# A change to a kernel

A Trainium2 kernel in Tile. Each change is traced through the code before it is run; then its result is given, and at the end why.

## The inputs

From the reference program:

~~~python
D_MODEL = 1024
BATCH = 1
SEQ = 512
DEPTH = 1
N_META = 16
EPS = 1e-6
DA_HEADS = 4
DA_HEAD_DIM = 64
DA_V_DIM = 2 * DA_HEAD_DIM
DA_WIDTH = DA_HEADS * DA_V_DIM
ROPE_THETA = 500000.0
ROPE_DIM = DA_HEAD_DIM // 4
Q_BLOCK = 128
GLA_HEADS = 4
GLA_DK = 64
GLA_DV = 128
GLA_WIDTH = GLA_HEADS * GLA_DV
GLA_GATE_RANK = 16
GLA_TAU = 16.0
GLA_CHUNK = 64
MIX_WIDTH = DA_WIDTH + GLA_WIDTH
IN_SIZES = (DA_HEADS * 2 * DA_HEAD_DIM, DA_HEADS * 2 * DA_HEAD_DIM, DA_WIDTH, GLA_HEADS * GLA_DK, GLA_HEADS * GLA_DK, GLA_WIDTH, GLA_WIDTH, GLA_GATE_RANK, GLA_GATE_RANK)
IN_WIDTH = sum(IN_SIZES)
PEER_HEADS = 8
PEER_NKEYS = 128
PEER_EXPERTS = PEER_NKEYS * PEER_NKEYS
PEER_KEY_DIM = 128
PEER_TOPK = 16
PEER_BLOCK = 256
GRID_W = 64
CTX_LEN = 256
D_FOURIER = 256
FOURIER_GROUPS = 4
D_CONV = 256
CONV_WIDTH = 31
N_NA_HEADS = 8
NA_HEAD_DIM = 64
D_NA = N_NA_HEADS * NA_HEAD_DIM
WIN_ROWS = 8
WIN_COLS = 16
QKV_START = D_FOURIER + 2 * D_CONV
KV_START = QKV_START + D_NA
N_MOD = 6
def setup_inputs(seed=0):
    out = dict(first_inputs(seed))
    for name, value in second_inputs(seed + 1).items():
        if name != "x":
            out[name + "_2"] = value
    return out
def setup_inputs(seed=0):
    import zlib
    import numpy as np
    out = dict(_drawn_inputs(seed))
    spreads = {}
    factors = {'da_subln_w': 3.25,
     'gla_gate_b_f': 2.976,
     'gla_gate_b_b': 3.168,
     'gla_norm_w': 3.85,
     'final_norm_w': 2.989,
     'norm1_g_2': 3.514,
     'conv_dw_b_2': 24.358,
     'conv_norm_g_2': 18.743,
     'conv_norm_b_2': 43.986,
     'conv_pw_b_2': 39.244,
     'na_rpb_2': 8.0,
     'norm2_g_2': 3.369,
     'ln2_w': 2.859}
    for name, (base, spread) in spreads.items():
        noise = np.random.default_rng([zlib.crc32(name.encode()), seed]).standard_normal(out[name].shape)
        drawn = base * np.exp(spread * noise) if base else spread * noise
        out[name] = jnp.asarray(drawn.astype(out[name].dtype))
    for name, factor in factors.items():
        out[name] = (out[name] * factor).astype(out[name].dtype)
    return out
~~~

## The kernel

This version passes the check below. Parts that the changes do not touch are left out, as marked.

~~~python
from contextlib import ExitStack
import numpy as np
import concourse.bass as bass
import concourse.tile as tile
from concourse import mybir
F32 = mybir.dt.float32
F32R = mybir.dt.float32r
BF16 = mybir.dt.bfloat16
I32 = mybir.dt.int32
U32 = mybir.dt.uint32
AF = mybir.ActivationFunctionType
OP = mybir.AluOpType
AX = mybir.AxisListType
PSUM = bass.MemoryType.PSUM
DRAM = bass.MemoryType.DRAM
D = 1024
KT = 8
N = 512
META = 16
T = N + META
EPS = 1e-6
LN_EPS = 1e-5
# ... lines 23 to 27 left out
COFF = {}
_o = 0
for _n, _w in COLS:
    COFF[_n] = (_o, _w)
    _o += _w
NCOL = _o
# ... lines 34 to 48 left out
    dq, dk, dv, gq, gk, gv, gr, zf, zb = np.split(w, np.cumsum([512, 512, 512, 256, 256, 512, 512, 16])[:8], axis=1)
    qk = np.concatenate([np.concatenate([gq[:, h * 64:h * 64 + 64], gk[:, h * 64:h * 64 + 64]], 1) for h in range(4)], 1)
    o['w1t'] = _ktile(np.concatenate([dq, dk, qk, gr], 1), 128)
    o['w1z'] = _ktile(np.concatenate([zf, zb], 1), 32)[0]
    o['w1v'] = np.concatenate([_ktile(dv, 512), _ktile(gv, 512)], 0).reshape(2, 128, 4, 1024).transpose(0, 2, 1, 3).copy()
    g2 = np.zeros((128, 4, 128), np.float32)
# ... lines 55 to 60 left out
    def col(v):
        return v.reshape(-1, 128).T
    gb = np.concatenate([i['gla_gate_b_f'][0].reshape(4, 64).T, i['gla_gate_b_b'][0].reshape(4, 64).T], 0)
    cols = dict(ln1=col(i['ln1_w'][0]), subln=col(i['da_subln_w'][0]), glanorm=col(i['gla_norm_w'][0]), gateb=gb,
                ln2=col(i['ln2_w'][0]), fin1=col(i['final_norm_w']), n1g=col(i['norm1_g_2'][0]),
                n2g=col(i['norm2_g_2'][0]), fin2=col(i['final_norm_g_2']), adab=col(i['ada_b_2'][0]),
                dwb=col(i['conv_dw_b_2'][0]), cng=col(i['conv_norm_g_2'][0]), cnb=col(i['conv_norm_b_2'][0]),
                pwb=col(i['conv_pw_b_2'][0]),
                dw=np.concatenate([i['conv_dw_w_2'][0][:, :128].T, i['conv_dw_w_2'][0][:, 128:].T], 1),
# ... lines 70 to 95 left out
    hf = np.zeros((128, 3), np.float32)
# ... lines 97 to 149 left out
def program(tc, a, dbg=None):
    dbg = dbg or {}
    nc = tc.nc
    V, S, PE, G = nc.vector, nc.scalar, nc.tensor, nc.gpsimd
    top = ExitStack()
    const = top.enter_context(tc.tile_pool(name="const", bufs=1))
    def dump(name, ap):
        if name in dbg:
            nc.sync.dma_start(dbg[name], ap)
    ident = const.tile([128, 128], F32, name="ident")
    nc.sync.dma_start(ident, a['ident'])
    cols = const.tile([128, NCOL], F32, name="cols")
    nc.sync.dma_start(cols, a['cols'])
    ones = const.tile([128, 128], F32, name="ones")
    V.memset(ones, 1.0)
    half = const.tile([128, 3], F32, name="half")
    nc.sync.dma_start(half, a['half'])
    biases = {}
    def cconst(v):
        if v not in biases:
            t = const.tile([128, 1], F32, name=f"c{len(biases)}")
            V.memset(t, v)
            biases[v] = t
        return biases[v]
    def col(name, k=0):
        o = COFF[name][0] + k
        return cols[:, o:o + 1]
    def mm3(out, lhs, rhs, first, last):
        PE.matmul(out, lhs[0], rhs[0], start=first, stop=False)
        PE.matmul(out, lhs[0], rhs[1], start=False, stop=False)
        PE.matmul(out, lhs[1], rhs[0], start=False, stop=last)
# ... lines 181 to 185 left out
    def split(hi, lo, raw):
        S.copy(hi, raw)
        V.tensor_sub(lo, raw, hi.bitcast(F32))
    def wsplit(pool, src, n=1024, bufs=4, tag="w", rbufs=3):
        raw = pool.tile([128, n], F32, name=tag + "raw", bufs=rbufs)
        nc.sync.dma_start(raw, src)
        hi = pool.tile([128, n], F32R, name=tag + "hi", bufs=bufs)
        lo = pool.tile([128, n], F32R, name=tag + "lo", bufs=bufs)
        split(hi, lo, raw)
        return hi, lo
    def rstd_of(pool, ps, n, feat, eps, tag="rs", bufs=1):
        y = pool.tile([128, n], F32, name=tag + "y", bufs=bufs)
        b = pool.tile([128, n], F32, name=tag + "b", bufs=bufs)
        S.activation(y, ps, AF.Ln, bias=cconst(eps), scale=1.0 / feat)
        S.activation(y, y, AF.Exp, scale=-0.5)
        V.tensor_mul(b, y, y)
        V.scalar_tensor_tensor(b, ps, eps * feat, b, op0=OP.add, op1=OP.mult)
        V.tensor_scalar(b, b, -0.5 / feat, 1.5, op0=OP.mult, op1=OP.add)
# ... lines 204 to 217 stand in the diff
    W2 = ap1.tile([128, 4, N], F32, name="W2")
    km = ap1.tile([128, 4, META], F32, name="km")
# ... lines 220 to 258 stand in the diff
                for k in range(KT):
                    w_ = (wh[:, k * 128:k * 128 + 128], wl[:, k * 128:k * 128 + 128])
                    for hf in range(2):
                        sl = slice(hf * 264, hf * 264 + 264)
                        mm3(p[:, hf, :264], w_, (xh[:, k, sl], xl[:, k, sl]), k == 0, k == KT - 1)
            else:
                p = psB()
# ... lines 266 to 275 stand in the diff
                S.activation(w1v[:, 0:264], p[:, 0, :264], AF.Copy, scale=half[:, 2:3])
                S.activation(w1v[:, 264:512], p[:, 1, :248], AF.Copy, scale=half[:, 2:3])
                w2v = W2[:, h]
                V.tensor_copy(w2v[0:64, 0:264], p[64:128, 0, :264])
                V.tensor_copy(w2v[0:64, 264:512], p[64:128, 1, :248])
                V.tensor_copy(km[0:64, h], p[64:128, 1, 248:264])
# ... lines 282 to 287 stand in the diff
            for k in range(KT):
                w_ = (wh[:, k * 32:k * 32 + 32], wl[:, k * 32:k * 32 + 32])
# ... lines 290 to 426 stand in the diff
            for h in range(2):
                p = psB()
                for b in range(4):
# ... lines 430 to 449 stand in the diff
                        for b in range(4):
                            sl = slice(b * 128, b * 128 + 128)
                            PE.matmul(p[:, sl], XK[:, h, sl], X[:, h, sl], start=True, stop=True)
                        p4 = p.rearrange("p (a b) -> p a b", a=4)
# ... lines 454 to 460 left out
                    elif s == 128:
                        p = psB()
                        for j in range(4):
                            i = j ^ 1
                            PE.matmul(p[:, j * 128:j * 128 + 128], XK[:, h, j * 128:j * 128 + 128],
                                      X[:, h, i * 128:i * 128 + 128], start=True, stop=True)
                        for j in range(4):
# ... lines 468 to 487 stand in the diff
            V.tensor_copy(sm[0:64, :, 0:META - 1], LG[0:64, hs, N + 1:T])
            d = 1
            while d < META:
                s2 = gp.tile([128, 2, META], F32, name="sm2", bufs=2)
                V.tensor_copy(s2, sm)
                V.tensor_add(sm[:, :, 0:META - d], s2[:, :, 0:META - d], s2[:, :, d:META])
                d *= 2
            S.activation(sm, sm, AF.Exp, scale=1.0 / 16)
            V.tensor_mul(sm, sm, km[:, hs])
            X = gp.tile([128, 2, N], F32, name="X", bufs=2)
# ... lines 498 to 519 stand in the diff
        PE.matmul(pn, ones, sq, start=k == 0, stop=k == KT - 1)
    hp_ = top.enter_context(tc.tile_pool(name="h", bufs=1, side="right"))
    h1 = hp_.tile([128, KT, N], F32, name="h1")
    hnp = ExitStack()
    hpool = hnp.enter_context(tc.tile_pool(name="hn", bufs=1, side="right"))
# ... lines 525 to 533 stand in the diff
            p = psB()
            for k in range(KT):
# ... lines 536 to 542 stand in the diff
            split(hn[0][:, k], hn[1][:, k], xp[:, k])
        for g in range(2):
            p = psB()
# ... lines 546 to 559 stand in the diff
    gnat = up.tile([128, 128], F32, name="gnat")
    iota = rp.tile([128, 128], F32, name="iota")
    nc.sync.dma_start(iota, a['iota'])
    ts = rp.tile([128, 4, 16, 16], F32, name="ts")
    ti = rp.tile([128, 4, 16, 16], U32, name="ti")
    with ExitStack() as es:
        wp = es.enter_context(tc.tile_pool(name="wq", bufs=1))
        skey = wp.tile([128, 16, 128], F32, name="skey")
        nc.sync.dma_start(skey, a['skey'])
        for j in range(16):
            wh, wl = wsplit(wp, a['peerq'][j], bufs=2)
# ... lines 571 to 591 left out
    def route(nt):
# ... lines 593 to 596 left out
        t1 = ts[:, nt, 1:16:2]
# ... lines 598 to 620 left out
        V.tensor_tensor(ab[1], bits[2], bits[3], op=OP.subtract)
        V.scalar_tensor_tensor(ab[1], bp2, 64.0, ab[1], op0=OP.is_lt, op1=OP.mult)
        V.tensor_tensor(ab[1], ab[1], bits[3], op=OP.add)
# ... lines 624 to 635 left out
        V.tensor_tensor(g, bs, bs[:, :, 0:1].to_broadcast([128, 8, 16]), op=OP.subtract)
        S.activation(g, g, AF.Exp)
        z = rp.tile([128, 8], F32, name="gz")
        V.reduce_sum(z, g, AX.X)
# ... lines 640 to 645 stand in the diff
        for j, t in enumerate((i1, i2, g)):
            PE.transpose(p[:, j * 128:j * 128 + 128], t, ident)
        trt = rp.tile([128, 3, 128], F32, name="trt", bufs=2)
        S.copy(trt, p[:, :384].rearrange("p (a b) -> p a b", a=3))
        neg = rp.tile([128, 2, 128], F32, name="neg", bufs=2)
        S.mul(neg, trt[:, 0:3:2], -1.0)
        for n0 in range(0, 128, 64):
            gs = rp.tile([128, 128, 64], F32, name="gs", bufs=2)
            for n1 in range(0, 64, 8):
                oa = rp.tile([128, 8, 128], F32, name="oa", bufs=2)
                ob = rp.tile([128, 8, 128], F32, name="ob", bufs=3)
                m = n0 + n1
                V.tensor_tensor(oa, iota[:, None, :].to_broadcast([128, 8, 128]),
# ... lines 659 to 665 stand in the diff
                        V.tensor_scalar(ob[:, q], iota, trt[:, 0, n:n + 1], trt[:, 2, n:n + 1], op0=OP.is_equal,
                                        op1=OP.mult)
                for q0 in range(0, 8, 4):
                    p = psR.tile([128, 512], F32, name="pg", bufs=4)
# ... lines 670 to 672 left out
            for q in range(0, 128, 32):
                nc.sync.dma_start(gd[q:q + 32, :, nt * 128 + n0:nt * 128 + n0 + 64].rearrange("a b n -> b a n"),
                                  gs[:, q:q + 32])
    for nt in range(3):
        spread(nt)
    i1, i2, g = route(3)
# ... lines 679 to 685 stand in the diff
    def prep_u(i):
        if i < 128:
            us[i] = wsplit(up, a['ut'][i], bufs=2, tag="u")
    def upass(i):
        wh, wl = us.pop(i)
# ... lines 691 to 706 left out
    vp = pe.enter_context(tc.tile_pool(name="vp", bufs=1))
    po = [[psO.tile([128, 512], F32, name=f"po{n}{d}") for d in range(2)] for n in range(3)]
    def prep_v(i):
# ... lines 710 to 713 left out
        wh, wl = wsplit(vp, a['v'][i * 128:i * 128 + 128], bufs=2, tag="v")
# ... lines 715 to 724 left out
    def vpass(i):
        wh, wl, ch, cl = vs.pop(i)
# ... lines 727 to 735 left out
        r = vp.tile([128, D], F32, name="gr", bufs=3)
        G.indirect_dma_start(r, None, src, bass.IndirectOffsetOnAxis(ap=idx[:, j:j + 1], axis=0))
        return r
    def gather_u(j):
        r = gath(a['u'], j)
        V.tensor_tensor_reduce(out=junk, in0=r, in1=hnat, scale=1.0, scalar=0.0, op0=OP.mult, op1=OP.add,
                               accum_out=aact[:, j:j + 1])
# ... lines 743 to 749 left out
    def gathers():
# ... lines 751 to 755 left out
        for j in range(128):
            gather_v(j)
            yield
    with tc.manual_schedule(engines={nc.vector.engine}):
# ... lines 760 to 772 stand in the diff
            if i >= NG - 1 and i < 127:
                upass(i + 1)
                prep_v(i + 1)
            vpass(i)
        for _ in gth:
            pass
    V.tensor_add(acc[0], acc[0], acc[1])
    for n in range(4):
        if n < 3:
            o = vp.tile([128, D], F32, name="gr", bufs=3)
# ... lines 783 to 786 left out
        for g in range(2):
            p = psU.tile([128, 512], F32, name="pu")
            for k in range(4):
                kk = 4 * g + k
# ... lines 791 to 795 left out
    dump('h2', h1)
    b2 = ExitStack()
    psx = ExitStack()
    ps = psx.enter_context(tc.tile_pool(name="ps2", bufs=1, space=PSUM))
# ... lines 800 to 826 stand in the diff
    V.tensor_add(mod, mod, cols[:, ab:ab + 48])
    V.tensor_add(modc, modc, cols[:, ab:ab + 16])
    scl = cp.tile([128, 3, KT], F32, name="scl")
    for j, (m, g) in enumerate(((mod[:, 8:16], 'n1g'), (modc[:, 8:16], 'n1g'), (mod[:, 32:40], 'n2g'))):
        o = COFF[g][0]
        V.scalar_tensor_tensor(scl[:, j], m, 1.0, cols[:, o:o + 8], op0=OP.add, op1=OP.mult)
    def modulated(pool, src, n, sc_, sh, hi, lo):
        pn = psB()
        for k in range(KT):
            norm_sum(pool, src[:, k], k, pn[:, :n])
        rs = rstd_of(pool, pn[:, :n], n, D, EPS)
# ... lines 838 to 842 left out
    with ExitStack() as es:
        fp = es.enter_context(tc.tile_pool(name="fin1", bufs=1))
        pn = psB()
        for k in range(KT):
            norm_sum(fp, h1[:, k], k, pn)
        rs = rstd_of(fp, pn, N, D, EPS)
# ... lines 849 to 852 left out
    np_ = nst.enter_context(tc.tile_pool(name="na", bufs=1))
    qz = np_.tile([128, 8, N], F32, name="qz")
# ... lines 855 to 865 left out
    with ExitStack() as es:
        lp = es.enter_context(tc.tile_pool(name="lat", bufs=1, side="right"))
        wp = es.enter_context(tc.tile_pool(name="w2", bufs=1, side="right"))
# ... lines 869 to 877 left out
        for j in (4, 5, 6, 7, 8, 9, 10, 11, 2, 3, 0, 1):
# ... lines 879 to 882 left out
            if j < 2:
                pv = p.rearrange("p (c r) -> p r c", r=8)
# ... lines 885 to 898 left out
        ws = [wsplit(wp, a['w2v'][c]) for c in range(4)]
# ... lines 900 to 915 left out
        ws = [wsplit(wp, a['w2u'][c]) for c in range(2)]
# ... lines 917 to 926 left out
    mixp = mp.enter_context(tc.tile_pool(name="mix2", bufs=1, side="right"))
    mix = [mixp.tile([128, KT, N], F32R, name=f"mx{j}") for j in range(2)]
    pc_ = "p (r c) -> p c r"
    with ExitStack() as es:
        vp = es.enter_context(tc.tile_pool(name="conv", bufs=1, side="right"))
# ... lines 932 to 949 left out
        rs = rstd_of(vp, p, N, 256, LN_EPS, tag="cr")
# ... lines 951 to 962 left out
        fp = es.enter_context(tc.tile_pool(name="fou", bufs=1, side="right"))
# ... lines 964 to 988 left out
        ap_ = es.enter_context(tc.tile_pool(name="natt", bufs=1, side="right"))
# ... lines 990 to 993 left out
            bias = ap_.tile([128, 256], F32, name="bias", bufs=4)
# ... lines 995 to 1030 left out
        with tc.tile_pool(name="dbgp", bufs=1) as dbp:
# ... lines 1032 to 1036 left out
        wp = es.enter_context(tc.tile_pool(name="wo2", bufs=1, side="right"))
# ... lines 1038 to 1046 left out
    with ExitStack() as es:
        lp = es.enter_context(tc.tile_pool(name="ml", bufs=1, side="right"))
        with ExitStack() as e2:
            hp2 = e2.enter_context(tc.tile_pool(name="ml1", bufs=1, side="right"))
# ... lines 1051 to 1055 left out
            sq = lp.tile([128, 32, N], F32, name="sq")
# ... lines 1057 to 1122 left out
~~~

## The check

Each version is built for the chip and then run in the instruction-level simulator with its race detector on. The run must end, and the outputs must be finite and agree with the reference within bounds. A version can fail by a data race, a semaphore race, a deadlock, NaN or inf, wrong values, a read of memory that it has not written, or a refusal by the build. The simulator fills memory that was never written with NaN and refuses most reads of bytes that still belong to an earlier tile. Tile gives a tile its slot at its first write; tiles of one tag take their slots in the order in which the code first writes them, while other ready work may be reordered; a deadlock over slots is found when the kernel is built.

## Change 1, to the kernel above

~~~diff
--- before.py
+++ after.py
@@ -204,14 +204,17 @@
         V.tensor_mul(y, y, b)
         return y
     act1 = ExitStack()
-    ap1 = act1.enter_context(tc.tile_pool(name="act1", bufs=1))
-    ps = act1.enter_context(tc.tile_pool(name="ps1", bufs=1, space=PSUM))
+    ap1 = act1.enter_context(tc.tile_pool(name="act1", bufs=1, side="right"))
+    ps1 = ExitStack()
+    ps = ps1.enter_context(tc.tile_pool(name="ps1", bufs=1, space=PSUM))
+    dram = top.enter_context(tc.tile_pool(name="dram", bufs=1, space=DRAM))
+    md = dram.tile([2, 6144], F32, name="md")
     def psA():
         return ps.tile([128, 2, 512], F32, name="psA", bufs=2)
     def psB():
         return ps.tile([128, 512], F32, name="psB", bufs=4)
-    qraw = ap1.tile([128, 4, N], F32, name="qraw")
-    kraw = ap1.tile([128, 4, T], F32, name="kraw")
+    qz = ap1.tile([128, 4, 2, N], F32, name="qz")
+    kr = ap1.tile([128, 4, T], F32, name="kr")
     dv = ap1.tile([128, 5, 512], F32, name="dv")
     gv = ap1.tile([128, 5, 512], F32, name="gv")
     W1 = ap1.tile([128, 4, N], F32, name="W1")
@@ -220,39 +223,115 @@
     gr = ap1.tile([128, 4, N], F32, name="gr")
     LG = ap1.tile([128, 4, T], F32, name="LG")
     lam = ap1.tile([128, 1], F32, name="lam")
-    V.memset(dv[:, 4, :], 0.0)
-    V.memset(gv[:, 4, :], 0.0)
-    V.memset(km, 0.0)
     with ExitStack() as es:
-        xp = es.enter_context(tc.tile_pool(name="xn", bufs=1, side="right"))
-        wp = es.enter_context(tc.tile_pool(name="w1", bufs=2, side="right"))
-        xT = xp.tile([128, KT, T], F32, name="xT")
-        for k in range(0, KT, 2):
-            nc.sync.dma_start(xT[:, k:k + 2], a['xT'][:, k:k + 2])
-        lv = xp.tile([128, 4, 64], F32, name="lv")
-        G.dma_start(lv, bass.AP(tensor=a['lamv'].tensor, offset=a['lamv'].offset, ap=[[0, 128], [64, 4], [1, 64]]))
-        lp = xp.tile([128, 2, 64], F32, name="lp")
-        V.tensor_mul(lp, lv[:, 0:4:2], lv[:, 1:4:2])
-        ls = xp.tile([128, 2], F32, name="ls")
-        V.reduce_sum(ls, lp, AX.X)
-        S.activation(ls, ls, AF.Exp)
-        V.tensor_sub(lam, ls[:, 0:1], ls[:, 1:2])
-        V.tensor_scalar(lam, lam, 0.8 - 0.6, -1.0, op0=OP.add, op1=OP.mult)
-        pn = psA()
-        for k in range(KT):
-            sq = xp.tile([128, T], F32, name="sq", bufs=2)
-            S.activation(sq, xT[:, k], AF.Square)
-            for hf in range(2):
-                PE.matmul(pn[:, hf, :264], ones, sq[:, hf * 264:hf * 264 + 264], start=k == 0, stop=k == KT - 1)
-        rs = rstd_of(xp, pn[:, :, :264], T, D, EPS)
+        xp = es.enter_context(tc.tile_pool(name="xn", bufs=1))
+        wp = es.enter_context(tc.tile_pool(name="w1", bufs=2))
         xh = xp.tile([128, KT, T], F32R, name="xh")
         xl = xp.tile([128, KT, T], F32R, name="xl")
-        for k in range(KT):
-            t = xp.tile([128, T], F32, name="xr", bufs=2)
-            V.scalar_tensor_tensor(t, xT[:, k], col('ln1', k), rs, op0=OP.mult, op1=OP.mult)
-            split(xh[:, k], xl[:, k], t)
+        sil = xp.tile([128, KT, 2], F32, name="sil")
+        def ada_load(j, kk):
+            w = wp.tile([128, 2, 512], F32, name="aw", bufs=4)
+            nc.sync.dma_start(w, a['ada'][j, kk].rearrange("p (a b) -> p a b", a=2))
+            return w
+        def ada_row(j, p, n):
+            r = wp.tile([2, 512], F32, name="ar", bufs=2)
+            S.copy(r[:n], p[:n])
+            nc.sync.dma_start(md[0:n, j * 512:j * 512 + 512], r[:n])
+        with ExitStack() as e2:
+            xq = e2.enter_context(tc.tile_pool(name="x0", bufs=1))
+            xT = xq.tile([128, KT, T], F32, name="xT")
+            for k in range(0, KT, 2):
+                nc.sync.dma_start(xT[:, k:k + 2], a['xT'][:, k:k + 2])
+            for j, n in enumerate(('c', 'cctx')):
+                o = COFF[n][0]
+                S.activation(sil[:, :, j], cols[:, o:o + 8], AF.Silu)
+            V.memset(dv[:, 4, :], 0.0)
+            V.memset(gv[:, 4, :], 0.0)
+            V.memset(km, 0.0)
+            G.memset(qz[64:128, :, 0], 0.0)
+            G.memset(qz[0:64, :, 1], 0.0)
+            lv = xq.tile([128, 4, 64], F32, name="lv")
+            G.dma_start(lv, bass.AP(tensor=a['lamv'].tensor, offset=a['lamv'].offset, ap=[[0, 128], [64, 4], [1, 64]]))
+            lp = xq.tile([128, 2, 64], F32, name="lp")
+            V.tensor_mul(lp, lv[:, 0:4:2], lv[:, 1:4:2])
+            ls = xq.tile([128, 2], F32, name="ls")
+            V.reduce_sum(ls, lp, AX.X)
+            S.activation(ls, ls, AF.Exp)
+            V.tensor_sub(lam, ls[:, 0:1], ls[:, 1:2])
+            V.tensor_scalar(lam, lam, 0.8 - 0.6, -1.0, op0=OP.add, op1=OP.mult)
+            pn = psA()
+            for k in range(KT):
+                sq = xq.tile([128, T], F32, name="sq", bufs=2)
+                S.activation(sq, xT[:, k], AF.Square)
+                for hf in range(2):
+                    PE.matmul(pn[:, hf, :264], ones, sq[:, hf * 264:hf * 264 + 264], start=k == 0, stop=k == KT - 1)
+            for j in range(2):
+                p = psB()
+                for kk in range(4):
+                    w = ada_load(j, kk)
+                    for k2 in range(2):
+                        k = 2 * kk + k2
+                        PE.matmul(p[:2], sil[:, k], w[:, k2], start=k == 0, stop=k == KT - 1)
+                ada_row(j, p, 2)
+            rs = rstd_of(xq, pn[:, :, :264], T, D, EPS)
+            for k in range(KT):
+                t = xq.tile([128, T], F32, name="xr", bufs=2)
+                V.scalar_tensor_tensor(t, xT[:, k], col('ln1', k), rs, op0=OP.mult, op1=OP.mult)
+                split(xh[:, k], xl[:, k], t)
+        sp = es.enter_context(tc.tile_pool(name="s1", bufs=1))
+        rope = sp.tile([128, 2, T], F32, name="rope")
+        nc.sync.dma_start(rope, a['rope'])
+        ropeP = sp.tile([128, 128], F32, name="ropeP")
+        nc.sync.dma_start(ropeP, a['ropeP'])
+        g2 = sp.tile([128, 4, 128], F32, name="g2")
+        nc.sync.dma_start(g2, a['g2'])
+        def ada_steps():
+            for j in range(2, 12):
+                n = 2 if j < 4 else 1
+                accs = [sp.tile([128, 512], F32, name=f"aa{q}", bufs=2) for q in range(n)]
+                for kk in range(4):
+                    w = ada_load(j, kk)
+                    for k2 in range(2):
+                        k = 2 * kk + k2
+                        for q in range(n):
+                            if k == 0:
+                                V.tensor_scalar(accs[q], w[:, k2], sil[:, k, q:q + 1], None, op0=OP.mult)
+                            else:
+                                V.scalar_tensor_tensor(accs[q], w[:, k2], sil[:, k, q:q + 1], accs[q], op0=OP.mult,
+                                                       op1=OP.add)
+                    yield
+                for q in range(n):
+                    p = psB()
+                    PE.matmul(p[:2], ones[:, :2], accs[q], start=True, stop=True)
+                    r = wp.tile([2, 512], F32, name="ar", bufs=2)
+                    S.copy(r[:1], p[:1])
+                    nc.sync.dma_start(md[q:q + 1, j * 512:j * 512 + 512], r[:1])
+        ada = ada_steps()
+        def ada_go(n):
+            for _ in range(n):
+                next(ada, None)
+        def halves(ap):
+            return ap.rearrange("p (a b) -> p a b", a=2)
+        def rotate(raw, j):
+            if j < 4:
+                p = psB()
+                PE.matmul(p, ropeP, raw[:, :N], start=True, stop=True)
+                t1 = sp.tile([128, T], F32, name="t1", bufs=2)
+                V.tensor_mul(t1[:, :N], p, rope[:, 1, :N])
+                V.tensor_mul(raw[:, :N], raw[:, :N], rope[:, 0, :N])
+                V.tensor_add(qz[0:64, j, 0], t1[0:64, :N], raw[0:64, :N])
+                V.tensor_add(qz[64:128, j, 1], t1[64:128, :N], raw[64:128, :N])
+            else:
+                p = psA()
+                for hf in range(2):
+                    PE.matmul(p[:, hf, :264], ropeP, raw[:, hf * 264:hf * 264 + 264], start=True, stop=True)
+                t1 = sp.tile([128, T], F32, name="t1", bufs=2)
+                V.tensor_mul(halves(t1), p[:, :, :264], halves(rope[:, 1]))
+                V.tensor_mul(raw, raw, rope[:, 0])
+                V.tensor_add(kr[:, j - 4], t1, raw)
+        later = []
         def projT(j):
-            wh, wl = wsplit(wp, a['w1t'][j])
+            wh, wl = wsplit(wp, a['w1t'][j], bufs=3)
             full = 4 <= j < 12
             if full:
                 p = psA()
@@ -266,10 +345,16 @@
                 for k in range(KT):
                     w_ = (wh[:, k * 128:k * 128 + 128], wl[:, k * 128:k * 128 + 128])
                     mm3(p, w_, (xh[:, k, :N], xl[:, k, :N]), k == 0, k == KT - 1)
+            while later:
+                later.pop()()
             if j < 4:
-                S.mul(qraw[:, j], p, 0.125)
+                raw = sp.tile([128, T], F32, name="raw", bufs=2)
+                S.mul(raw[:, :N], p, 0.125)
+                later.append(lambda: rotate(raw, j))
             elif j < 8:
-                S.copy(kraw[:, j - 4].rearrange("p (a b) -> p a b", a=2), p[:, :, :264])
+                raw = sp.tile([128, T], F32, name="raw", bufs=2)
+                S.copy(halves(raw), p[:, :, :264])
+                later.append(lambda: rotate(raw, j))
             elif j < 12:
                 h = j - 8
                 w1v = W1[:, h]
@@ -282,6 +367,7 @@
                 V.tensor_copy(w2v[64:128, :], w1v[0:64, :])
             else:
                 S.activation(gr[:, j - 12], p, AF.Silu)
+            ada_go(3)
         def projz():
             wh, wl = wsplit(wp, a['w1z'], 256, tag="wz", bufs=1, rbufs=1)
             p = psA()
@@ -290,137 +376,145 @@
                 for hf in range(2):
                     sl = slice(hf * 264, hf * 264 + 264)
                     mm3(p[:32, hf, :264], w_, (xh[:, k, sl], xl[:, k, sl]), k == 0, k == KT - 1)
-            z = xp.tile([128, T], F32, name="z")
-            V.memset(z, 0.0)
-            S.copy(z[:32].rearrange("p (a b) -> p a b", a=2), p[:32, :, :264])
-            g2 = xp.tile([128, 4, 128], F32, name="g2")
-            nc.sync.dma_start(g2, a['g2'])
-            for h in range(4):
-                p = psA()
-                for hf in range(2):
-                    PE.matmul(p[:, hf, :264], g2[:, h], z[:, hf * 264:hf * 264 + 264], start=True, stop=True)
-                zz = xp.tile([128, T], F32, name="zz", bufs=2)
-                e = xp.tile([128, T], F32, name="ze", bufs=2)
-                S.activation(zz.rearrange("p (a b) -> p a b", a=2), p[:, :, :264], AF.Identity, bias=col('gateb', h))
-                S.activation(e, zz, AF.Abs)
-                S.activation(e, e, AF.Exp, scale=-1.0)
-                S.activation(e, e, AF.Ln, bias=cconst(1.0))
-                V.scalar_tensor_tensor(LG[:, h], zz, 0.0, e, op0=OP.min, op1=OP.subtract)
+            z = sp.tile([128, T], F32, name="z")
+            G.memset(z, 0.0)
+            S.copy(halves(z[:32]), p[:32, :, :264])
+            def gates():
+                e = sp.tile([128, 4, T], F32, name="ze")
+                for h in range(4):
+                    p = psA()
+                    for hf in range(2):
+                        PE.matmul(p[:, hf, :264], g2[:, h], z[:, hf * 264:hf * 264 + 264], start=True, stop=True)
+                    S.activation(halves(LG[:, h]), p[:, :, :264], AF.Identity, bias=col('gateb', h))
+                    S.activation(e[:, h], LG[:, h], AF.Abs)
+                    S.activation(e[:, h], e[:, h], AF.Exp, scale=-1.0)
+                for h in range(4):
+                    S.activation(e[:, h], e[:, h], AF.Ln, bias=cconst(1.0))
+                    V.scalar_tensor_tensor(LG[:, h], LG[:, h], 0.0, e[:, h], op0=OP.min, op1=OP.subtract)
+            later.append(gates)
         def projV(j, dst):
-            ws = [wsplit(wp, a['w1v'][j, c]) for c in range(4)]
+            pp = [psB() for _ in range(4)] + [psA()[:, 0]]
+            for c in range(4):
+                wh, wl = wsplit(wp, a['w1v'][j, c], bufs=3)
+                for t in range(5):
+                    m = 128 if t < 4 else META
+                    tl = slice(t * 128, t * 128 + m)
+                    for k in (2 * c, 2 * c + 1):
+                        o = (k % 2) * 512
+                        mm3(pp[t][:m], (xh[:, k, tl], xl[:, k, tl]), (wh[:, o:o + 512], wl[:, o:o + 512]), k == 0,
+                            k == KT - 1)
+                ada_go(2)
             for t in range(5):
                 m = 128 if t < 4 else META
-                p = psB()
-                for k in range(KT):
-                    wh, wl = ws[k // 2]
-                    o = (k % 2) * 512
-                    tl = slice(t * 128, t * 128 + m)
-                    mm3(p[:m], (xh[:, k, tl], xl[:, k, tl]), (wh[:, o:o + 512], wl[:, o:o + 512]), k == 0, k == KT - 1)
-                S.copy(dst[:m, t], p[:m])
+                S.copy(dst[:m, t], pp[t][:m])
+        projz()
+        for j in range(8, 12):
+            projT(j)
+        projV(1, gv)
         for j in range(8):
             projT(j)
         projV(0, dv)
-        projz()
-        for j in range(8, 16):
+        for j in range(12, 16):
             projT(j)
-        projV(1, gv)
-    dump('qraw', qraw)
-    dump('kraw', kraw)
-    dump('dv', dv)
-    dump('LG', LG)
-    mixp = act1.enter_context(tc.tile_pool(name="mix", bufs=1))
-    mix = [mixp.tile([128, KT, N], F32R, name=f"mix{j}") for j in range(2)]
-    def headnorm(pool, p, wcol, extra, hi_dst, lo_dst):
-        sq = pool.tile([128, N], F32, name="hsq", bufs=2)
-        S.activation(sq, p, AF.Square)
-        pn = psB()
-        PE.matmul(pn, ones, sq, start=True, stop=True)
-        r = rstd_of(pool, pn, N, 128, EPS, tag="hr", bufs=2)
-        t = pool.tile([128, N], F32, name="ht", bufs=2)
-        pv = "p (r c) -> p c r"
-        V.scalar_tensor_tensor(t.rearrange("p (c r) -> p c r", r=8), p.rearrange(pv, r=8), wcol,
-                               r.rearrange(pv, r=8), op0=OP.mult, op1=OP.mult)
-        if extra is not None:
-            V.tensor_mul(t.rearrange("p (c r) -> p c r", r=8), t.rearrange("p (c r) -> p c r", r=8),
-                         extra.rearrange(pv, r=8))
-        split(hi_dst, lo_dst, t)
+        ada_go(999)
+    mrp = ExitStack()
+    mixr = mrp.enter_context(tc.tile_pool(name="mixr", bufs=1)).tile([128, KT, N], F32, name="mixr")
     with ExitStack() as es:
+        hn_ = es.enter_context(tc.tile_pool(name="hno", bufs=1, side="right"))
+        def headnorm(o, wcol, gates, dst):
+            sq = hn_.tile([128, 2, N], F32, name="hsq")
+            S.activation(sq, o, AF.Square)
+            pn = psA()
+            for h in range(2):
+                PE.matmul(pn[:, h], ones, sq[:, h], start=True, stop=True)
+            r = rstd_of(hn_, pn.rearrange("p a b -> p (a b)"), 2 * N, 128, EPS, tag="hr").rearrange("p (a b) -> p a b", a=2)
+            pv = "p h (r c) -> p h c r"
+            d = dst.rearrange("p h (c r) -> p h c r", r=8)
+            for h in range(2):
+                V.scalar_tensor_tensor(d[:, h], o.rearrange(pv, r=8)[:, h], wcol, r.rearrange(pv, r=8)[:, h], op0=OP.mult,
+                                       op1=OP.mult)
+                if gates is not None:
+                    V.tensor_mul(d[:, h], d[:, h], gates.rearrange(pv, r=8)[:, h])
         dp = es.enter_context(tc.tile_pool(name="da", bufs=1, side="right"))
-        rope = dp.tile([128, 2, T], F32, name="rope")
-        nc.sync.dma_start(rope, a['rope'])
-        ropeP = dp.tile([128, 128], F32, name="ropeP")
-        nc.sync.dma_start(ropeP, a['ropeP'])
         subw = dp.tile([128, 1], F32, name="subw")
         V.tensor_scalar(subw, col('subln'), 1.0 - (0.8 - 0.6), None, op0=OP.mult)
-        for h in range(4):
-            p = psB()
-            PE.matmul(p, ropeP, qraw[:, h], start=True, stop=True)
-            t1 = dp.tile([128, T], F32, name="t1", bufs=2)
-            t2 = dp.tile([128, T], F32, name="t2", bufs=2)
-            V.tensor_mul(t1[:, :N], p, rope[:, 1, :N])
-            V.tensor_mul(t2[:, :N], qraw[:, h], rope[:, 0, :N])
-            qz = dp.tile([128, 2, N], F32, name="qz", bufs=2)
-            V.memset(qz[64:128, 0], 0.0)
-            V.memset(qz[0:64, 1], 0.0)
-            V.tensor_add(qz[0:64, 0], t1[0:64, :N], t2[0:64, :N])
-            V.tensor_add(qz[64:128, 1], t1[64:128, :N], t2[64:128, :N])
-            p = psA()
-            for hf in range(2):
-                PE.matmul(p[:, hf, :264], ropeP, kraw[:, h, hf * 264:hf * 264 + 264], start=True, stop=True)
-            t1 = dp.tile([128, T], F32, name="t1", bufs=2)
-            t2 = dp.tile([128, T], F32, name="t2", bufs=2)
-            kr = dp.tile([128, T], F32, name="kr", bufs=2)
-            V.tensor_mul(t1.rearrange("p (a b) -> p a b", a=2), p[:, :, :264], rope[:, 1].rearrange("p (a b) -> p a b", a=2))
-            V.tensor_mul(t2, kraw[:, h], rope[:, 0])
-            V.tensor_add(kr, t1, t2)
-            aT = dp.tile([128, 5, N], F32, name="aT", bufs=1)
-            V.memset(aT[:, 4], 0.0)
-            for nt in range(4):
-                Z = dp.tile([128, 2], F32, name="Z", bufs=4)
-                nm = dp.tile([128, 2], F32, name="nm", bufs=4)
-                pc = []
-                for c in range(2):
-                    p = psA()
-                    for hf in range(2):
-                        PE.matmul(p[:, hf, :264], qz[:, c, nt * 128:nt * 128 + 128], kr[:, hf * 264:hf * 264 + 264],
-                                  start=True, stop=True)
-                    V.reduce_max(nm[:, c:c + 1], p[:, :, :264], AX.XY, negate=True)
-                    e = dp.tile([128, T], F32, name=f"e{c}", bufs=2)
-                    S.activation(e.rearrange("p (a b) -> p a b", a=2), p[:, :, :264], AF.Exp, bias=nm[:, c:c + 1],
-                                 accum_out=Z[:, c:c + 1])
-                    pc.append(e)
-                r = dp.tile([128, 2], F32, name="rZ", bufs=4)
-                V.reciprocal(r, Z)
-                V.tensor_mul(r[:, 1:2], r[:, 1:2], lam)
-                V.tensor_scalar(pc[0], pc[0], r[:, 0:1], None, op0=OP.mult)
-                V.scalar_tensor_tensor(pc[0], pc[1], r[:, 1:2], pc[0], op0=OP.mult, op1=OP.add)
-                pt = psB()
-                for kb in range(4):
-                    PE.transpose(pt[:, kb * 128:kb * 128 + 128], pc[0][:, kb * 128:kb * 128 + 128], ident)
-                S.copy(aT[:, 0:4, nt * 128:nt * 128 + 128], pt.rearrange("p (a b) -> p a b", a=4))
-                pt = psB()
-                PE.transpose(pt[:META, :128], pc[0][:, N:T], ident)
-                S.copy(aT[:META, 4, nt * 128:nt * 128 + 128], pt[:META, :128])
+        aTm = [dp.tile([128, N], F32, name=f"aTm{j}") for j in range(2)]
+        for t in aTm:
+            G.memset(t, 0.0)
+        ds = {}
+        def da_scores(i):
+            h, nt = divmod(i, 4)
+            Z = dp.tile([128, 2], F32, name="Z", bufs=4)
+            nm = dp.tile([128, 2], F32, name="nm", bufs=4)
+            pc = []
+            for c in range(2):
+                p = psA()
+                for hf in range(2):
+                    PE.matmul(p[:, hf, :264], qz[:, h, c, nt * 128:nt * 128 + 128], kr[:, h, hf * 264:hf * 264 + 264],
+                              start=True, stop=True)
+                V.reduce_max(nm[:, c:c + 1], p[:, :, :264], AX.XY, negate=True)
+                e = dp.tile([128, T], F32, name=f"e{c}", bufs=2)
+                S.activation(e.rearrange("p (a b) -> p a b", a=2), p[:, :, :264], AF.Exp, bias=nm[:, c:c + 1],
+                             accum_out=Z[:, c:c + 1])
+                pc.append(e)
+            r = dp.tile([128, 2], F32, name="rZ", bufs=4)
+            V.reciprocal(r, Z)
+            V.tensor_mul(r[:, 1:2], r[:, 1:2], lam)
+            S.activation(pc[0], pc[0], AF.Copy, scale=r[:, 0:1])
+            V.scalar_tensor_tensor(pc[0], pc[1], r[:, 1:2], pc[0], op0=OP.mult, op1=OP.add)
+            ds[i] = pc[0]
+        def da_turn(i):
+            h, nt = divmod(i, 4)
+            e = ds.pop(i)
+            if nt == 0:
+                ds['a'] = dp.tile([128, 4, N], F32, name="aT")
+                ds['m'] = psB()
+            pt = psB()
+            for kb in range(4):
+                PE.transpose(pt[:, kb * 128:kb * 128 + 128], e[:, kb * 128:kb * 128 + 128], ident)
+            PE.transpose(ds['m'][:META, nt * 128:nt * 128 + 128], e[:, N:T], ident)
+            S.copy(ds['a'][:, :, nt * 128:nt * 128 + 128], pt.rearrange("p (a b) -> p a b", a=4))
+            if nt == 3:
+                S.copy(aTm[h % 2][:META], ds['m'][:META])
+        def da_out(i):
+            h, nt = divmod(i, 4)
+            if nt < 3:
+                return
             p = psB()
             for kb in range(5):
-                PE.matmul(p, dv[:, kb, h * 128:h * 128 + 128], aT[:, kb], start=kb == 0, stop=kb == 4)
-            headnorm(dp, p, subw, None, mix[0][:, h], mix[1][:, h])
-    with ExitStack() as es:
+                rhs = ds['a'][:, kb] if kb < 4 else aTm[h % 2]
+                PE.matmul(p, dv[:, kb, h * 128:h * 128 + 128], rhs, start=kb == 0, stop=kb == 4)
+            if h % 2 == 0:
+                ds['o'] = dp.tile([128, 2, N], F32, name="do")
+            S.copy(ds['o'][:, h % 2], p)
+            if h % 2:
+                headnorm(ds['o'], subw, None, mixr[:, h - 1:h + 1])
+        def da_all():
+            for t in range(16 + 2):
+                if t < 16:
+                    da_scores(t)
+                if 0 <= t - 1 < 16:
+                    da_turn(t - 1)
+                if 0 <= t - 2:
+                    da_out(t - 2)
+                yield
         gp = es.enter_context(tc.tile_pool(name="gla", bufs=1, side="right"))
         sib = gp.tile([128, 6, 128], F32, name="sib")
         nc.sync.dma_start(sib, a['sib'])
-        for hp in range(2):
+        ATm = [gp.tile([128, 2, N], F32, name="ATm")]
+        G.memset(ATm[0], 0.0)
+        def gla_all():
+            for hp in range(2):
+                yield from gla_pair(hp)
+        def gla_pair(hp):
             hs = slice(2 * hp, 2 * hp + 2)
             P = gp.tile([128, 2, N], F32, name="P")
             Q = gp.tile([128, 2, N], F32, name="Q")
             V.tensor_copy(P[0:64], LG[0:64, hs, :N])
-            V.memset(P[64:128], 0.0)
+            G.memset(P[64:128], 0.0)
             V.tensor_copy(Q[64:128], LG[64:128, hs, :N])
-            V.memset(Q[0:64], 0.0)
-            tot = LG[:, hs, :N]
+            G.memset(Q[0:64], 0.0)
             AT = gp.tile([128, 2, 4, N], F32, name="AT", bufs=1)
-            ATm = gp.tile([128, 2, N], F32, name="ATm", bufs=1)
-            V.memset(ATm, 0.0)
             def diag(h):
                 full = AT[:, h]
                 return bass.AP(tensor=full.tensor, offset=full.offset, ap=[full.ap[0], [N + 128, 4], [1, 128]])
@@ -430,20 +524,10 @@
                     sl = slice(b * 128, b * 128 + 128)
                     PE.matmul(p[:, sl], W2[:, 2 * hp + h, sl], W1[:, 2 * hp + h, sl], start=True, stop=True)
                 S.copy(diag(h), p.rearrange("p (a b) -> p a b", a=4))
-            s = 1
-            while s <= 256:
-                nb = N // (2 * s)
-                def eo(ap, par):
-                    return ap.rearrange("p h (n t s) -> p h n t s", t=2, s=s)[:, :, :, par]
-                X = gp.tile([128, 2, N], F32, name="X", bufs=2)
-                XK = gp.tile([128, 2, N], F32, name="XK", bufs=2)
-                E = gp.tile([128, 2, N], F32, name="E", bufs=2)
-                S.activation(eo(E, 1), eo(P, 1), AF.Exp, scale=1.0 / 16)
-                S.activation(eo(E, 0), eo(Q, 0), AF.Exp, scale=1.0 / 16)
-                V.tensor_mul(eo(X, 1), eo(E, 1), eo(W1[:, hs], 1))
-                V.tensor_mul(eo(X, 0), eo(E, 0), eo(W2[:, hs], 0))
-                S.activation(eo(XK, 0), eo(X, 0), AF.Copy, scale=half[:, 0:1])
-                S.activation(eo(XK, 1), eo(X, 1), AF.Copy, scale=half[:, 1:2])
+            yield
+            def eo(ap, par, s):
+                return ap.rearrange("p h (n t s) -> p h n t s", t=2, s=s)[:, :, :, par]
+            def products(s, X, XK):
                 for h in range(2):
                     if s <= 64:
                         p = psB()
@@ -468,20 +552,39 @@
                             i = j ^ 1
                             S.copy(AT[:, h, j, i * 128:i * 128 + 128], p[:, j * 128:j * 128 + 128])
                     else:
-                        p = psA()
-                        for j in range(4):
-                            o = 256 if j < 2 else 0
-                            PE.matmul(p[:, j // 2, (j % 2) * 256:(j % 2) * 256 + 256], XK[:, h, j * 128:j * 128 + 128],
-                                      X[:, h, o:o + 256], start=True, stop=True)
-                        S.copy(AT[:, h, 0:2, 256:512], p[:, 0].rearrange("p (a b) -> p a b", a=2))
-                        S.copy(AT[:, h, 2:4, 0:256], p[:, 1].rearrange("p (a b) -> p a b", a=2))
+                        for g in range(2):
+                            p = psB()
+                            o = 256 if g == 0 else 0
+                            for j in range(2):
+                                jj = 2 * g + j
+                                PE.matmul(p[:, j * 256:j * 256 + 256], XK[:, h, jj * 128:jj * 128 + 128],
+                                          X[:, h, o:o + 256], start=True, stop=True)
+                            S.copy(AT[:, h, 2 * g:2 * g + 2, o:o + 256], p.rearrange("p (a b) -> p a b", a=2))
+            tot = LG[:, hs, :N]
+            prev = None
+            s = 1
+            while s <= 256:
+                nb = N // (2 * s)
+                X = gp.tile([128, 2, N], F32, name="X", bufs=2)
+                XK = gp.tile([128, 2, N], F32, name="XK", bufs=2)
+                E = gp.tile([128, 2, N], F32, name="E", bufs=2)
+                S.activation(eo(E, 1, s), eo(P, 1, s), AF.Exp, scale=1.0 / 16)
+                S.activation(eo(E, 0, s), eo(Q, 0, s), AF.Exp, scale=1.0 / 16)
+                V.tensor_mul(eo(X, 1, s), eo(E, 1, s), eo(W1[:, hs], 1, s))
+                V.tensor_mul(eo(X, 0, s), eo(E, 0, s), eo(W2[:, hs], 0, s))
+                S.activation(eo(XK, 0, s), eo(X, 0, s), AF.Copy, scale=half[:, 0:1])
+                S.activation(eo(XK, 1, s), eo(X, 1, s), AF.Copy, scale=half[:, 1:2])
                 t4 = tot.rearrange("p h (n t) -> p h n t", t=2)
-                V.tensor_add(eo(P, 1), eo(P, 1), t4[:, :, :, 0, None].to_broadcast([128, 2, nb, s]))
+                V.tensor_add(eo(P, 1, s), eo(P, 1, s), t4[:, :, :, 0, None].to_broadcast([128, 2, nb, s]))
                 if s < 256:
-                    V.tensor_add(eo(Q, 0), eo(Q, 0), t4[:, :, :, 1, None].to_broadcast([128, 2, nb, s]))
+                    V.tensor_add(eo(Q, 0, s), eo(Q, 0, s), t4[:, :, :, 1, None].to_broadcast([128, 2, nb, s]))
                     nt_ = gp.tile([128, 2, nb], F32, name=f"tot{s}")
                     V.tensor_add(nt_, t4[:, :, :, 0], t4[:, :, :, 1])
                     tot = nt_
+                if prev is not None:
+                    products(*prev)
+                prev = (s, X, XK)
+                yield
                 s *= 2
             sm = gp.tile([128, 2, META], F32, name="sm")
             V.memset(sm, 0.0)
@@ -498,22 +601,35 @@
             E = gp.tile([128, 2, N], F32, name="E", bufs=2)
             S.activation(E, P, AF.Exp, scale=1.0 / 16)
             V.tensor_mul(X, E, W1[:, hs])
+            products(*prev)
+            yield
             for h in range(2):
                 p = psB()
                 PE.matmul(p[:META], sm[:, h], X[:, h], start=True, stop=True)
-                S.copy(ATm[:META, h], p[:META])
+                S.copy(ATm[0][:META, h], p[:META])
+            yield
+            o = hn_.tile([128, 2, N], F32, name="ho")
             for h in range(2):
                 p = psB()
                 hh = 2 * hp + h
                 for kb in range(5):
-                    rhs = AT[:, h, kb] if kb < 4 else ATm[:, h]
+                    rhs = AT[:, h, kb] if kb < 4 else ATm[0][:, h]
                     PE.matmul(p, gv[:, kb, hh * 128:hh * 128 + 128], rhs, start=kb == 0, stop=kb == 4)
-                headnorm(gp, p, col('glanorm'), gr[:, hh], mix[0][:, 4 + hh], mix[1][:, 4 + hh])
-    if 'mix' in dbg:
-        with tc.tile_pool(name="dbgp", bufs=1) as dbp:
-            m = dbp.tile([128, KT, N], F32, name="m")
-            V.tensor_add(m, mix[0].bitcast(F32), mix[1].bitcast(F32))
-            dump('mix', m)
+                S.copy(o[:, h], p)
+            headnorm(o, col('glanorm'), gr[:, hs], mixr[:, 4 + 2 * hp:6 + 2 * hp])
+            yield
+        da, gla = da_all(), gla_all()
+        nd, ng = 18, 26
+        for t in range(ng):
+            next(gla, None)
+            while nd and (18 - nd) * ng < 18 * (t + 1):
+                next(da, None)
+                nd -= 1
+        for g in (da, gla):
+            for _ in g:
+                pass
+    act1.close()
+    dump('mixr', mixr)
     def norm_sum(pool, src, k, pn, tag="nsq"):
         sq = pool.tile([128, src.shape[-1]], F32, name=tag, bufs=2)
         S.activation(sq, src, AF.Square)
@@ -525,9 +641,12 @@
     hn = [hpool.tile([128, KT, N], F32R, name=f"hn{j}") for j in range(2)]
     hnat = hpool.tile([128, D], F32, name="hnat")
     with ExitStack() as es:
-        wp = es.enter_context(tc.tile_pool(name="wo", bufs=1, side="right"))
+        wp = es.enter_context(tc.tile_pool(name="wo", bufs=1))
+        mix = [wp.tile([128, KT, N], F32R, name=f"mix{j}") for j in range(2)]
         xp = wp.tile([128, KT, N], F32, name="xp")
         nc.sync.dma_start(xp, a['xTp'])
+        for k in range(KT):
+            split(mix[0][:, k], mix[1][:, k], mixr[:, k])
         pn = psB()
         for d in range(KT):
             wh, wl = wsplit(wp, a['wout'][d], bufs=2)
@@ -536,7 +655,9 @@
                 w_ = (wh[:, k * 128:k * 128 + 128], wl[:, k * 128:k * 128 + 128])
                 mm3(p, w_, (mix[0][:, k], mix[1][:, k]), k == 0, k == KT - 1)
             V.tensor_add(h1[:, d], p, xp[:, d])
-            norm_sum(wp, h1[:, d], d, pn)
+            if d:
+                norm_sum(wp, h1[:, d - 1], d - 1, pn)
+        norm_sum(wp, h1[:, KT - 1], KT - 1, pn)
         rs = rstd_of(wp, pn, N, D, EPS)
         for k in range(KT):
             V.scalar_tensor_tensor(xp[:, k], h1[:, k], col('ln2', k), rs, op0=OP.mult, op1=OP.mult)
@@ -546,14 +667,14 @@
             for k in range(4):
                 PE.transpose(p[:, k * 128:k * 128 + 128], xp[:, 4 * g + k, ND:], ident)
             S.copy(hnat[:, g * 512:g * 512 + 512], p)
-    act1.close()
+    mrp.close()
+    ps1.close()
     dump('h1', h1)
     pe = ExitStack()
     psU = pe.enter_context(tc.tile_pool(name="psU", bufs=2, space=PSUM))
     rt = ExitStack()
     psR = rt.enter_context(tc.tile_pool(name="psR", bufs=1, space=PSUM))
     up = pe.enter_context(tc.tile_pool(name="up", bufs=1))
-    dram = pe.enter_context(tc.tile_pool(name="dram", bufs=1, space=DRAM))
     gd = dram.tile([128, 128, ND], F32, name="gd")
     rp = rt.enter_context(tc.tile_pool(name="rp", bufs=1))
     idx = up.tile([128, 128], I32, name="idx")
@@ -640,6 +761,7 @@
         V.reciprocal(z, z)
         V.tensor_tensor(g, g, z[:, :, None].to_broadcast([128, 8, 16]), op=OP.mult)
         return res[0], res[1], g.rearrange("p a b -> p (a b)")
+    ACTB = (1, 4, 6)
     def spread(nt):
         i1, i2, g = route(nt)
         p = psR.tile([128, 512], F32, name="pg", bufs=4)
@@ -659,7 +781,7 @@
                                 trt[:, 1, m:m + 8, None].to_broadcast([128, 8, 128]), op=OP.is_equal)
                 for q in range(8):
                     n = m + q
-                    if n1 % 16:
+                    if (n1 // 8) % 8 in ACTB:
                         S.activation(ob[:, q], iota, AF.Abs, bias=neg[:, 0, n:n + 1])
                         S.activation(ob[:, q], ob[:, q], AF.Relu, scale=neg[:, 1, n:n + 1], bias=trt[:, 2, n:n + 1])
                     else:
@@ -679,7 +801,7 @@
     V.tensor_copy(gnat, g)
     V.scalar_tensor_tensor(i1, i1, 128.0, i2, op0=OP.mult, op1=OP.add)
     V.tensor_copy(idx, i1)
-    NG = 36
+    NG = 48
     ges = {}
     sd = dram.tile([NG, 128, ND], F32, name="sd")
     us, vs = {}, {}
@@ -760,13 +882,14 @@
         gth = gathers()
         prep_v(0)
         done, cost = 0, 0
-        total = (128 - NG) * 2 + NG
+        WV = 0.5
+        total = (128 - NG) * 2 + NG * WV
         for i in range(128):
             if i + 2 < 128 and i + 2 >= NG:
                 prep_u(i + 2)
             if i + 1 < NG:
                 prep_v(i + 1)
-            cost += 2 if i >= NG else 1
+            cost += 2 if i >= NG else WV
             while done < 256 * cost // total:
                 next(gth, None)
                 done += 1
@@ -800,27 +923,8 @@
     def psB():
         return ps.tile([128, 512], F32, name="psB", bufs=8)
     cp = b2.enter_context(tc.tile_pool(name="cond", bufs=1))
-    dram = b2.enter_context(tc.tile_pool(name="dram2", bufs=1, space=DRAM))
-    md = dram.tile([2, 6144], F32, name="md")
-    sil = cp.tile([128, KT, 2], F32, name="sil")
-    for j, n in enumerate(('c', 'cctx')):
-        o = COFF[n][0]
-        S.activation(sil[:, :, j], cols[:, o:o + 8], AF.Silu)
     mod = cp.tile([128, 48], F32, name="mod")
     modc = cp.tile([128, 16], F32, name="modc")
-    with ExitStack() as es:
-        wp = es.enter_context(tc.tile_pool(name="ada", bufs=1))
-        for j in range(12):
-            p = psB()
-            for kk in range(4):
-                w = wp.tile([128, 2, 512], F32, name="aw", bufs=4)
-                nc.sync.dma_start(w, a['ada'][j, kk].rearrange("p (a b) -> p a b", a=2))
-                for k2 in range(2):
-                    k = 2 * kk + k2
-                    PE.matmul(p[:2], sil[:, k], w[:, k2], start=k == 0, stop=k == KT - 1)
-            r = wp.tile([2, 512], F32, name="ar", bufs=2)
-            S.copy(r, p[:2])
-            nc.sync.dma_start(md[:, j * 512:j * 512 + 512], r)
     nc.sync.dma_start(mod, md[0].rearrange("(k p) -> p k", p=128))
     nc.sync.dma_start(modc, md[1, :2048].rearrange("(k p) -> p k", p=128))
     ab = COFF['adab'][0]
~~~

### Trace

1. Hunks in order.
   - Pools: `act1` moves right, `ps1` gets its own stack, and a top-level DRAM pool with `md` appears. `qz`/`kr` replace `qraw`/`kraw`.
   - Input stage: new pools `x0` and `s1`, ada rows on PE (j 0, 1) and in `ada_steps`, and `rotate`.
   - `projT`/`projz`/`projV`: closures deferred in `later`, `ada_go`, and five PSUM accumulators held across `c`.
   - Attention: `headnorm` over two heads into F32 `mixr`; DA split into `da_scores`/`da_turn`/`da_out`; GLA as a generator, `products` one level late, shared `ATm`.
   - Output projection: `mix` split from `mixr`, `norm_sum` one step late, `mrp`/`ps1` closed afterwards.
   - Tail: `ACTB` choice, `NG = 48`, `WV = 0.5`, and the old ada block removed.

2. Space in the projection stage, in bytes per partition.
   - `act1`: 16384 + 8448 + 10240 + 10240 + 8192 + 8192 + 256 + 8192 + 8448 + lam, about 78720.
   - `xn`: 2 × 16896 + 64 = 33856.
   - `w1`: `aw` 16384, `ar` 4096, w raw/hi/lo 9 × 4096 = 36864, wz 3072; total 60416.
   - `s1`: 4224 + 512 + 2048 + 8192 (`aa0`, `aa1`) + 4224 + 4224 + 2112 + 8448 = 33984.
   - The sum is about 207,000. The Trainium skill's SBUF page leaves about 208 KiB, so about 6,000 remain for `const`.
   - `ident` and `ones` take 1024. `cols` is `NCOL * 4`; the printed entries give about 190 columns, near 800 bytes, and `COLS` is left out. The printed lines fit.

3. Does `ada_go` inside `projV` lock the psB slots? Calls to `next` before `projV(1)`: four `projT` × 3 = 12. Call 13, at c = 0, runs the tail of j = 4 and asks `p = psB()`, while `pp[0..3]` hold all four slots since their first writes at c = 0. That matmul waits for `S.copy(dst[:m, t], pp[t][:m])`. The copies need the c = 1..3 matmuls, which depend only on `wh`, `wl`, `xh`, `xl`, and their tiles already have slots, so they can be scheduled ahead as ready work. Accumulator `aa0` for j = 6 needs j = 4's slot back, and its four `aw` tiles fit the four slots. No weight load for `projV` depends on ada. There is no cycle. `projV(0)` comes after 44 calls, and 41 exhaust the generator.

4. Are the deferred closures bound correctly? `raw` and `j` in `lambda: rotate(raw, j)` are locals of one `projT` call. `rotate(7)` is popped in `projT(12)`, and `gates` in `projT(8)`. Nothing remains in `later` at the end. At `projT(8)` one psA holds `p` and the gates cycle through the other, so two slots suffice.

5. Who writes `qz`? G.memset covers rows 64–127 of half 0 and rows 0–63 of half 1; `rotate` writes the complementary rows for j = 0..3. `kr[:, j - 4]` is filled for j = 4..7. Complete before `da_scores`.

6. `md`: j 0–1 write both rows through `ada_row`; j 2–3 write q = 0, 1; j 4–11 write row 0. The reads are `md[0]` whole and `md[1, :2048]`, which is j 0..3. Every byte read is written.

7. The DA pipeline by hand. `da_all` at trip t runs `da_scores(t)`, then `da_turn(t - 1)`, then `da_out(t - 2)`.
   - t = 1: `da_turn(0)`, h = 0, nt = 0, makes `ds['a']` (call it A0) and `ds['m']`, writing columns 0–127.
   - t = 2, 3: `da_turn(1)`, `da_turn(2)`; `da_out(0)`, `da_out(1)` return because nt < 3.
   - t = 4: `da_turn(3)` writes columns 384–511 of A0 and copies `ds['m']` into `aTm[0]`; `da_out(2)` returns.
   - t = 5: `da_turn(4)` has h = 1, nt = 0, so `ds['a'] = dp.tile([128, 4, N], F32, name="aT")` rebinds the entry to A1 and `S.copy(ds['a'][:, :, nt * 128:nt * 128 + 128], ...)` writes columns 0–127 only. Then `da_out(3)`, h = 0, nt = 3, takes `rhs = ds['a'][:, kb]`, which is now A1.

8. Is there any name through which `da_out(3)` still reaches A0? `ds['o']` and `aTm[h % 2]` are separate; the only source for kb < 4 is `ds['a']`. The matmul's moving operand is all 512 columns of A1, of which 128–511 are written by `da_turn(5..7)` at t = 6..8, later in the code. Tile therefore orders those writes after this read.

9. What lies in those bytes? "aT" has one buffer from the pool's `bufs=1`, so A1 takes A0's slot once A0's accessors are done. A0 has no reader at all, only its four copies. Columns 128–511 of A1 thus still hold A0's bytes when PE reads them: bytes of an earlier tile, which the simulator refuses. The same happens at t = 9 and t = 13. Only h = 3 escapes, since at t = 17 no turn precedes `da_out(15)`.

10. Does GLA fail sooner? X/XK have two slots. Level s keeps its pair until `products` in the next trip, where the new pair takes the other slot, and the third pair waits for the first's release. `products(*prev)` after the final X likewise reads the s = 256 pair. `ATm[0]` is zeroed once and rows 0–15 rewritten per pair, so the rest stays zero. PSUM needs 4 psA banks + 4 psB banks = 8, and `ds['m']` holds one psB while three rotate.

11. Remaining spots. New engine operands: G.memset is on SBUF only; `V.tensor_mul(t1, p, rope)` has one PSUM input; `pn` in `headnorm` covers two adjacent banks written by separate matmuls. `act1` closes after its right-side children, and `mrp` after `wo`. `ACTB` picks three of eight groups and both branches fill `ob`. With WV, total = 160 + 24 = 184 and the last trip gives 256 × 184 // 184 = 256. The users of `NG` are partly left out.

12. Weighing: the slot pressure in step 3 resolves by reordering and the space in step 2 fits, tightly. The `ds['a']` rebinding before `da_out` is certain on every schedule, because it is decided while the code is traced. The first symptom expected is a refused read of `aT` columns 128–511 in the kb = 0 matmul of head 0's output, before any output comparison could show the wrong values.

Verdict before the run: it reads memory that it has not written, or goes out of bounds (chance of passing: 4 in 100).

### Result

The version read memory that it had not written, or went out of bounds.

~~~text
RuntimeError: Attempt to read data for sbuf tensor aT_2033 (id: 285) accessed memory that's potentially conflicting with
  - aT_1776 (line 470, 
~~~

## Trying a fix

Steps 7 to 9 found it: aT_2033 is the tile that da_turn(4) put in ds['a'], read by da_out(3), and aT_1776 is the earlier "aT" in the single slot. Line 470 belongs to aT_1776; the message is cut there. da_out must precede da_turn.

~~~diff
--- before.py
+++ after.py
@@ -494,8 +494,8 @@
                 if t < 16:
                     da_scores(t)
+                if 0 <= t - 2:
+                    da_out(t - 2)
                 if 0 <= t - 1 < 16:
                     da_turn(t - 1)
-                if 0 <= t - 2:
-                    da_out(t - 2)
                 yield
         gp = es.enter_context(tc.tile_pool(name="gla", bufs=1, side="right"))
~~~

At t = 5, da_out(3) now reads the tile and aTm[0] finished at t = 4 before da_turn(4) rebinds ds['a']; t = 9 and t = 13 follow suit, and t = 17 is unchanged. The single "aT" slot is then released before its next first write. No tile or byte is added; ds['m'] still holds one psB of four. The remaining risk is a hidden fault in the tail, the left-out NG code or the ada slot pressure of step 3. Chance of passing: 86 in 100.

The patched version passed the check.

The run confirms the reorder: the patched version passed the simulator, and was not run on a chip. It cures the fault, since `da_out` takes `ds['a']` while the name still holds its own head's tile. It gives up only the place of `da_turn` ahead of `da_out` within a trip; the one-trip lag between stages stays. `ds['m']` and `ds['o']` need no mending: neither is rebound before its last use.

## Why change 1 failed

The deciding rule is Python's: `ds['a']` is looked up when the matmul is traced, so a stage that runs after the rebinding names the new tile. Tile orders accesses to the tile it is given and cannot tell that another was meant. The refusal of an earlier tile's bytes is the check's stated rule. Before the change, `aT` was a local of one `for h` iteration, which also held the output matmul.

A chip would be harmed, by the code: with no checker, head 0 would use head 1's probabilities in columns 0–127, with head 0's own old bytes beyond; heads 1 and 2 likewise go wrong, finite. Head 3 escapes.

The trace in hindsight. The forecast was right. Step 7 decided it, by running trip t = 5 by hand; steps 8 and 9 followed the unwritten columns to the slot's earlier owner. Recounted: about 207,000 bytes in step 2, call 13 and 41 calls in step 3, and 160 + 24 = 184 in step 11 all hold. The pass of the patched version, which keeps one aT buffer, closes the slot and space doubts of steps 2 and 3 for it. Step 2's `cols` size and step 11's `NG` users rested partly on left-out lines.

To carry over. When a loop is split into stages that run one trip apart, check each entry shared between stages: run the trip where the producer begins its next item before the consumer takes the last, and see which tile the name then holds.
